# A change to a kernel

A Trainium2 kernel in raw Bass. Each change is traced through the code before it is run; then its result is given, and at the end why.

## The inputs

From the reference program:

~~~python
D_MODEL = 1024
BATCH = 1
SEQ = 512
DEPTH = 2
RMS_EPS = 1e-6
L2_EPS = 1e-6
CHUNK = 64
CONV_K = 4
GDN_HEADS = 4
GDN_DK = 128
GDN_DV = 128
HGRN_HEADS = 4
HGRN_DK = 128
HGRN_DV = 128
RET_HEADS = 4
RET_DK = D_MODEL // RET_HEADS
RET_DV = 2 * RET_DK
ROPE_BASE = 10000.0
N_GROUPS = 4
EXPERTS_PER_GROUP = 4
N_EXPERTS = N_GROUPS * EXPERTS_PER_GROUP
D_EXPERT = 256
TOP_K_INNER = 2
N_EVEN = (DEPTH + 1) // 2
N_ODD = DEPTH // 2
GDN_QK_W = GDN_HEADS * GDN_DK
GDN_V_W = GDN_HEADS * GDN_DV
GDN_CONV_W = 2 * GDN_QK_W + GDN_V_W
HGRN_K_W = HGRN_HEADS * HGRN_DK
HGRN_V_W = HGRN_HEADS * HGRN_DV
EVEN_SPLITS = (GDN_CONV_W, GDN_V_W, GDN_HEADS, GDN_HEADS, HGRN_K_W, HGRN_K_W, HGRN_V_W, HGRN_V_W)
EVEN_IN = sum(EVEN_SPLITS)
EVEN_MIX_W = GDN_V_W + HGRN_V_W
RET_QK_W = RET_HEADS * RET_DK
RET_V_W = RET_HEADS * RET_DV
ODD_SPLITS = (RET_QK_W, RET_QK_W, RET_V_W, RET_V_W)
ODD_IN = sum(ODD_SPLITS)
ODD_MIX_W = RET_V_W
kernel_name = 'hybrid_gdn_hgrn2_retnet_hmoe'
def setup_inputs(seed: int = 0) -> dict:
    key = jax.random.key(seed)
    ks = jax.random.split(key, 24)
    f32 = jnp.float32
    def normal(k, shape, scale):
        return scale * jax.random.normal(k, shape, f32)
    def gain(k, shape):
        return 1.0 + 0.02 * jax.random.normal(k, shape, f32)
    dt = jnp.exp(jax.random.uniform(ks[6], (N_EVEN, GDN_HEADS), f32, math.log(1e-3), math.log(1e-1)))
    return {
        'x': normal(ks[0], (BATCH, SEQ, D_MODEL), 1.0),
        'norm_mix_w': gain(ks[1], (DEPTH, D_MODEL)),
        'norm_ffn_w': gain(ks[2], (DEPTH, D_MODEL)),
        'even_w_in': normal(ks[3], (N_EVEN, D_MODEL, EVEN_IN), D_MODEL ** -0.5),
        'gdn_conv_w': normal(ks[4], (N_EVEN, CONV_K, GDN_CONV_W), CONV_K ** -0.5),
        'gdn_a_log': jnp.log(jax.random.uniform(ks[5], (N_EVEN, GDN_HEADS), f32, 1.0, 16.0)),
        'gdn_dt_bias': dt + jnp.log(-jnp.expm1(-dt)),
        'gdn_norm_w': gain(ks[7], (N_EVEN, GDN_DV)),
        'hgrn_lb_logits': normal(ks[8], (DEPTH + 1, HGRN_K_W), 0.1),
        'hgrn_norm_w': gain(ks[9], (N_EVEN, HGRN_DV)),
        'even_w_out': normal(ks[10], (N_EVEN, EVEN_MIX_W, D_MODEL), EVEN_MIX_W ** -0.5),
        'odd_w_in': normal(ks[11], (N_ODD, D_MODEL, ODD_IN), D_MODEL ** -0.5),
        'ret_norm_w': gain(ks[12], (N_ODD, RET_DV)),
        'odd_w_out': normal(ks[13], (N_ODD, ODD_MIX_W, D_MODEL), ODD_MIX_W ** -0.5),
        'router_c_w': normal(ks[14], (DEPTH, D_MODEL, N_GROUPS), D_MODEL ** -0.5),
        'router_c_b': normal(ks[15], (DEPTH, N_GROUPS), 0.01),
        'router_f_w': normal(ks[16], (DEPTH, D_MODEL, N_EXPERTS), D_MODEL ** -0.5),
        'router_f_b': normal(ks[17], (DEPTH, N_EXPERTS), 0.01),
        'moe_w_gate_up': normal(ks[18], (DEPTH, N_EXPERTS, D_MODEL, 2 * D_EXPERT), D_MODEL ** -0.5),
        'moe_w_down': normal(ks[19], (DEPTH, N_EXPERTS, D_EXPERT, D_MODEL), D_EXPERT ** -0.5),
        'final_norm_w': gain(ks[20], (D_MODEL,)),
    }
def setup_inputs(seed=0):
    import zlib
    import numpy as np
    out = dict(_drawn_inputs(seed))
    spreads = {}
    factors = {'hgrn_lb_logits': 8.0,
     'ret_norm_w': 4.38,
     'router_c_b': 4.778,
     'router_f_b': 4.415,
     'final_norm_w': 2.957}
    for name, (base, spread) in spreads.items():
        noise = np.random.default_rng([zlib.crc32(name.encode()), seed]).standard_normal(out[name].shape)
        drawn = base * np.exp(spread * noise) if base else spread * noise
        out[name] = jnp.asarray(drawn.astype(out[name].dtype))
    for name, factor in factors.items():
        out[name] = (out[name] * factor).astype(out[name].dtype)
    return out
~~~

## The kernel

This version passes the check below. Parts that the changes do not touch are left out, as marked.

~~~python
from contextlib import ExitStack
import concourse.bass as bass
from concourse import mybir
import numpy as np
F32 = mybir.dt.float32
F32R = mybir.dt.float32r
I32 = mybir.dt.int32
I8 = mybir.dt.int8
BF16 = mybir.dt.bfloat16
U32 = mybir.dt.uint32
ALU = mybir.AluOpType
ACT = mybir.ActivationFunctionType
# ... lines 13 to 16 left out
NT = SEQ // P
# ... lines 18 to 24 left out
NE = 16
# ... lines 26 to 33 left out
SLOT_TILES = NE + 7
# ... lines 35 to 238 left out
def build(nc, a, out):
    ctx = ExitStack()
    with ctx:
# ... lines 242 to 258 left out
        ident = sb("ident", [P, P])
# ... lines 260 to 266 left out
        with nc.sbuf_tensor("slot_token", [P, 1024], F32R) as tokens:
# ... lines 268 to 270 left out
        vnew = sb("vnew", [P, 512])
# ... lines 272 to 275 left out
        idx = sb("slot_rows", [P, 2, SLOT_TILES], I32)
        cur = sb("cur_rows", [P, 4], U32)
        eid = sb("overflow_expert", [1, 8], I32)
        ps = ctx.enter_context(nc.psum_tensor("ps", [P, 8, 512], F32))
# ... lines 280 to 335 left out
        expg = (Stmp[:, :], vnew[:, :])
# ... lines 337 to 365 left out
        rtemp = (S[:, :], vnew[:, :])
# ... lines 367 to 383 left out
        YP = [reg(at, 2048).rearrange("p (j d) -> p j d", j=2) for at in (12288, 14336, 2048, 4096)]
        no_rows = reg(15360, 1024)
        late_hi, late_lo = v3(rounded(9216, 2048), 2), v3(rounded(7168, 2048), 2)
        over_x, over_y = over_xt[:, :], over_yt[:, :]
        slot_token = [tokens[:, 512 * e:512 * e + 512] for e in range(2)]
# ... lines 389 to 393 left out
        def s_(name):
            if name not in SEM:
                SEM[name] = sem(name)
            return SEM[name]
# ... lines 398 to 504 left out
        def cols(T, w=P):
            return slice(T * w, T * w + w)
        def mm3(dst, lh, ll, rh, rl, first, last):
            nc.tensor.matmul(dst, lh, rh, start=first, stop=False)
            nc.tensor.matmul(dst, lh, rl, start=False, stop=False)
            return nc.tensor.matmul(dst, ll, rh, start=False, stop=last)
        NORM_W = [a["norm_mix_w"][0], a["norm_ffn_w"][0], a["norm_mix_w"][1], a["norm_ffn_w"][1], a["final_norm_w"]]
        def x_ready(n, T):
# ... lines 513 to 516 left out
            return s_(f"moe_added{n // 2 - 1}"), T + 1
# ... lines 518 to 540 left out
        iotas = reg(RO + 1366, 43 + SLOT_TILES + P)
        iota8, offs16, limits, past16 = iotas[:, 0:8], iotas[:, 8:24], iotas[:, 24:27], iotas[:, 27:43]
        iotaA, iotaB = iotas[:, 43:43 + SLOT_TILES], iotas[:, 43 + SLOT_TILES:43 + SLOT_TILES + P]
        tokv = reg(RO + 1560, 16)
        beaten_by = reg(RO + 1576, NE)
        hitA = v3(bf(RO + 1592, 8 * (SLOT_TILES - NE)), 8)
        hotA = v3(bf(RO + 1684, 16 * NE), 8)
        hotO = v3(bf(RO + 1812, 16 * (SLOT_TILES - NE)), 8)
        hotB = v3(bf(RO + 1868, 8 * P), 8)
        empty = bf(RO + 2500, 2 * NE)
        logits_at = ps[:, 0:2, 0:40].rearrange("p b (t c) -> p t b c", t=2)
        rows_at, over_at = ps[:, 7, 0:2 * NE], ps[:, 7, P:P + 2 * (SLOT_TILES - NE)]
        place_at = ps[:, 2, 64:144]
        rowf = reg(RO + 2530, SLOT_TILES)
        eidf = reg(RO + 2380, 8)
        cmp7 = reg(RO + 2388, 112)
        nw = reg(RO + 2554 + 8, KD)
# ... lines 558 to 564 stand in the diff
        def overflow_sp(sp, l):
            n = overflow_flag(sp, l)
            with sp.If(n > 0):
                with sp.Fori(0, 7) as j:
                    sp.wait_ge(s_(f"ov_stored{l}"), j + 1)
                    settle(sp)
                    e = sp.value_load(eid[0:1, bass.ds(j, 1)], min_val=0, max_val=NE - 1)
                    wg = a["moe_w_gate_up"][l].rearrange("e (p k) c -> p e (k c)", k=KD)[:, bass.ds(e, 1), :].squeeze(1)
                    wd = a["moe_w_down"][l].rearrange("e (k p) c -> p e k c", p=P)[:, bass.ds(e, 1), :, :].squeeze(1)
                    sp.dma_start(ovWg.rearrange("p k c -> p (k c)"), wg).then_inc(s_(f"ov_w{l}"), 16)
                    sp.dma_start(ovWd, wd).then_inc(s_(f"ov_w{l}"), 16)
        def settle(eng):
            eng.wait_ge(hi_done, 1)
        gate_cell = sb("gate_cell", [P, 1])
        block = ctx.enter_context(nc.Block())
        @block.sync
        def _(sp):
# ... lines 582 to 595 left out
            sp.dma_start(ident[:, :], a["c_ident"]).then_inc(s_("ident_loaded"), 16)
# ... lines 597 to 622 left out
            def load_early_rows(l):
# ... lines 624 to 628 left out
                sp.dma_start(YP[0][:, 0, :], src[0][:, 0, :]).then_inc(s_("yp_loaded0"), 16)
                sp.dma_start(YP[0][:, 1, :], src[0][:, 1, :]).then_inc(s_("yp_second0"), 16)
                for T in range(1, NT):
                    sp.dma_start(YP[T], src[T]).then_inc(s_(f"yp_loaded{T}"), 16)
# ... lines 633 to 657 left out
        def _(pool):
# ... lines 659 to 679 left out
            def moe(l):
# ... lines 681 to 750 left out
                with pool.If(n > 0):
# ... lines 752 to 755 left out
                    for T in range(NT):
                        pool.wait_ge(s_(f"yp_loaded{T}"), 16 * (l + 1))
# ... lines 758 to 817 left out
        def _(act):
            A = Line(act, "act")
            dense_reads = [0]
            def hi(i):
# ... lines 822 to 825 left out
                act.activation(columns_of(i, wh[:, i % NSPL, :, :]), raw_columns(i), ACT.Copy).then_inc(hi_done, 1)
# ... lines 827 to 829 left out
            def consts():
                act.wait_ge(s_("consts_loaded"), 16 * 10)
                A(act.activation(wba_h[:, :, :], wba_raw, ACT.Copy), s_("consts_split"))
                act.wait_ge(s_("lb_args"), 1)
                A(act.activation(lbt[:, 0:12], lbt[:, 0:12], ACT.Exp), s_("consts_split"))
            def square(n, T):
                act.wait_ge(*x_ready(n, T))
                A(act.activation(squares(n), X[:, T, :], ACT.Square, scale=DM ** -0.5, accum_out=ss[:, T:T + 1]), s_("norm_ss"))
            def transposed(n, T):
                for g in range(2):
                    name = ("hT", n, T, g)
                    tile_is_ready(act, name)
                    if n == 2:
                        for j in range(4):
                            k = 4 * g + j
                            A(act.activation(HTH[:, k, cols(T)], tile(name)[:, cols(j)], ACT.Copy, scale=nw1[:, k:k + 1]),
                              s_("hT_hi_made") if j == 3 else None)
                        continue
                    A(act.activation(HTH[:, 4 * g:4 * g + 4, cols(T)], v3(tile(name), 4), ACT.Copy), s_("hT_hi_made"))
# ... lines 849 to 872 left out
            def roots():
                act.wait_ge(s_("norm_r"), 8 + NT)
                for T in range(NT):
                    A(act.activation(rdiag[:, cols(T)], ident[:, :], ACT.Copy, scale=rs[:, T:T + 1]), s_("rs_diag"))
            def xT(l, half, T):
                name = ("xT", l, half, T)
                tile_is_ready(act, name)
                A.read(act.activation(hTf[:, 4 * half:4 * half + 4, cols(T)], v3(tile(name), 4), ACT.Copy), name)
            def outnorm(l, db):
# ... lines 882 to 899 left out
                A(act.activation(hrow(NT - 1), hrow(NT - 1), ACT.Copy, scale=rs[:, NT - 1:NT]))
# ... lines 901 to 907 left out
            def yT(l, kh, Ts):
# ... lines 909 to 913 left out
                for T in Ts:
                    for g in range(2):
                        name = ("yT", l, kh, T, g)
                        tile_is_ready(act, name)
                        scale = head_w[:, g:g + 1] if l == 0 else 1.0
                        A(act.activation(H[:, 4 * g:4 * g + 4, cols(T)], v3(tile(name), 4), ACT.Copy, scale=scale), s_("hT_hi_made"))
            def gates_act():
                act.wait_ge(s_("z_ready"), 1)
                A(act.activation(esp, esp, ACT.Exp, scale=-1.0), s_("gate_exp"))
                A(act.activation(alog, alog, ACT.Exp), s_("gate_exp"))
                A(act.activation(beta, beta, ACT.Tanh, scale=0.5), s_("gate_exp"))
# ... lines 925 to 928 left out
            def copy(name, dst):
                tile_is_ready(act, name)
                A.read(act.activation(dst, tile(name), ACT.Copy), name)
# ... lines 932 to 948 left out
            def w_keys(g):
                for n in range(2):
# ... lines 951 to 953 left out
                    A.read(act.activation(keys, tile(name).rearrange("p (h c s) -> p h c s", h=2, c=4), ACT.Copy), name)
            def scan_out(nm, c, c0):
                T, r, t = c // 2, half(c % 2), tile((nm, c))
                tile_is_ready(act, (nm, c))
                A(act.activation(Y0[r, T, c0:c0 + 256], t[half(0), 0:256], ACT.Copy, scale=DK ** -0.5))
                A.read(act.activation(Y0[r, T, c0 + 256:c0 + 512], t[half(1), 0:256], ACT.Copy, scale=DK ** -0.5), (nm, c))
            def onorm(w, Ts):
                act.wait_ge(s_("scan_done"), 1)
                for T in Ts:
# ... lines 963 to 968 left out
                    for h in range(NH):
                        A(act.activation(onsq[:, T % 2, cols(h)], y[:, cols(h)], ACT.Square, accum_out=oss[:, 4 * T + h:4 * T + h + 1]),
                          s_("o_sq"))
            def hstate():
                for T in range(NT):
                    tile_is_ready(act, ("kd", T))
                    A.read(act.activation(KDT[:, T, :], tile(("kd", T)), ACT.Copy), ("kd", T))
            def taps(db, t):
# ... lines 977 to 980 left out
                A(act.activation((QF if db == 0 else convolved)[:, t, :], src, ACT.Copy, scale=vec[:, 36 + n:37 + n]))
                A(act.activation(craw[:, t % 2, :], src, ACT.Copy), dense_read["act"])
            def evac(db, ts_=tuple(range(4))):
# ... lines 984 to 1004 left out
                elif which == "hf":
                    for t in range(4):
                        src = dense_tile(db, t)
                        A(act.activation(HK[:, t, :], src, ACT.Tanh, scale=0.5), rd)
# ... lines 1009 to 1012 left out
                elif which == "hi":
                    for t in range(4):
                        src = dense_tile(db, t)
                        A(act.activation(HI[:, t, :], src, ACT.Copy), rd)
# ... lines 1017 to 1025 left out
                elif kind == "odd_in":
                    nm, h = which
                    if nm in ("rq", "rk"):
                        half_of = rq_half if nm == "rq" else rk_half
                        for hh in range(2):
                            for c in range(2):
                                act.wait_ge(s_("rot_full"), 4 * rot_index(db) + 2 * hh + c + 1)
                                A(act.activation(half_of(hh, c, 0), rot_temp(hh, c), ACT.Copy), s_("rot_hi"))
                    elif nm == "rv":
                        if h > 0:
                            tile_is_ready(act, ("ro", h - 1, NT - 1))
                        for t in range(4):
                            src = dense_tile(db, t)
                            A(act.activation(rv_half(t, 0), src, ACT.Copy, scale=rs[:, t:t + 1]), s_("rv_hi"))
                    else:
                        act.wait_ge(s_("rot_ready"), 4 * (h // 2) + 4)
                        for t in range(4):
# ... lines 1043 to 1046 left out
                            A(act.activation(gt[:, t % 2, :], src, ACT.Silu, scale=rs[:, t:t + 1]), rd)
            def ro(h):
                for T in range(NT):
                    name = ("ro", h, T)
                    tile_is_ready(act, name)
                    A(act.activation(Y1[:, T, h * RDV:(h + 1) * RDV], tile(name), ACT.Copy))
# ... lines 1053 to 1055 left out
            def moe(l):
# ... lines 1057 to 1073 left out
                def expert(it, par):
                    E = it * 2 + (16 * l + par)
                    b = m + 4 + 6 * par
                    last = isinstance(it, int) and it == NE // 2 - 1
                    def hi_in(j):
                        n = b + j
                        act.wait_ge(raw_loaded[RAW_SLOTS[in_turn(n, it)]], raw_loaded_at(n, it))
                        act.wait_ge(used, it * 12 + (6 * NE * l + n - m - NSPL + 1))
                        act.activation(wh[:, n % NSPL, :, :], raw_at(in_turn(n, it)), ACT.Copy).then_inc(hi_done, 1)
                    act.wait_ge(s_("aT_ready"), E + 1)
                    act.activation(HTH[:, 4 + par, 0:256], ps[:, 6, 0:256], ACT.Copy).then_inc(s_("aT_hi"), 1)
                    n0 = 0
                    if not last or par == 0:
                        n0 = 4
                        for j in (3, 4, 5, 6):
                            hi_in(j)
                        silu(E + 1, 1 - par, it * 12 + (6 * NE * l + 6 * par + 8))
# ... lines 1091 to 1096 stand in the diff
                    act.wait_ge(s_("ysb_free"), E + 1)
                    if last:
                        act.wait_ge(s_("late_ready"), 64 * (l + 1))
                    for hf in range(2):
                        c = slice(512 * hf, 512 * hf + 512)
                        act.wait_ge(used, it * 12 + (6 * NE * l + 6 * par + 4 + n0 + hf + 1))
                        if last:
                            act.activation(late_hi[:, par, c], ps[:, 2 + hf, :], ACT.Copy, scale=w_slot[:, par:par + 1]).then_inc(s_("y_read"), 1)
                            continue
                        act.activation(ysb[:, par, c], ps[:, 2 + hf, :], ACT.Copy).then_inc(s_("y_read"), 1)
                        if hf == 0:
                            hi_in(8)
                for n in range(4):
                    expert(*divmod(n, 2))
# ... lines 1111 to 1122 left out
                with act.If(n > 0):
                    with act.Fori(0, 7) as j:
                        for g in range(2):
                            act.wait_ge(s_(f"ov_by_pe{l}"), j * 6 + (g + 1))
                            act.activation(hTf[:, 4 * g:4 * g + 4, 0:P], v3(ps[:, 4 + g, :], 4), ACT.Copy).then_inc(s_(f"ov_xTr{l}"), 1)
# ... lines 1128 to 1130 left out
                        act.activation(hTf[:, 0:2, P:2 * P], ps[:, 6, 0:256].rearrange("p (k n) -> p k n", k=2), ACT.Copy).then_inc(s_(f"ov_aTr{l}"), 1)
                        for hf in range(2):
                            act.wait_ge(s_(f"ov_by_pe{l}"), j * 6 + (hf + 5))
                            act.activation(over_y[:, 512 * hf:512 * hf + 512], ps[:, (1, 7)[hf], :], ACT.Copy).then_inc(s_(f"ov_y{l}"), 1)
                    act.wait_ge(s_(f"ov_stored{l}"), SLOT_TILES - NE + 1)
                    src = y2_dram[l].rearrange("(T p j) d -> T p j d", p=P, j=2)
                    for T in range(NT):
                        act.dma_start(YP[T], src[T]).then_inc(s_(f"ov_w{l}"), 16)
            def xT_hi(l, e, par):
                for g in range(2):
                    act.wait_ge(s_("xT_ready"), e * 2 + (32 * l + g + 1))
                    act.activation(HTH[:, 2 * par + g, :], ps[:, 4 + g, :], ACT.Copy).then_inc(s_("xT_hi"), 1)
# ... lines 1143 to 1228 left out
        def _(dve):
# ... lines 1230 to 1249 left out
            def combine(l, T, j):
                dve.wait_ge(s_("yp_second0" if T == 0 and j == 1 else f"yp_loaded{T}"), 16 * (l + 1))
                D(stt(X[:, T, :], YP[T][:, j, :], w_early[:, 2 * T + j:2 * T + j + 1], X[:, T, :], ALU.mult, ALU.add))
            def late_low(l, e, hf):
# ... lines 1254 to 1256 left out
                stt(late_lo[:, e, c], ps[:, 2 + hf, :], w_slot[:, e:e + 1], late_hi[:, e, c].bitcast(F32), ALU.mult, ALU.subtract)\
                    .then_inc(s_("late_low_made"), 1)
            def add_late(l, T):
                dve.wait_ge(s_("late_rows"), 4 * l + T + 1)
                b = late_banks(l, T)
                D(tt(v3(X[:, T, :], 2), v3(X[:, T, :], 2), ps[:, b:b + 2, :], ALU.add), s_(f"moe_added{l}"))
            def norm(n):
                if n in (2, 4):
                    l = n // 2 - 1
                    combine(l, 0, 0)
                    combine(l, 0, 1)
                    late_low(l, 1, 0)
                    late_low(l, 1, 1)
                    combine(l, 1, 0)
                    add_late(l, 0)
                    combine(l, 1, 1)
                    add_late(l, 1)
                if n == 2:
                    dve.wait_ge(s_("wb_loaded"), 32)
                    lo_tiles(("hT", n, 0), 0)
                    for i in range(4):
                        lo(first_piece(10) + i)
                    for T in range(1, NT):
                        if T + 1 < NT:
                            combine(0, T + 1, 0)
                            combine(0, T + 1, 1)
                            add_late(0, T + 1)
                        lo_tiles(("hT", n, T), T)
                    return
                if n == 4:
                    def last(T):
                        dve.wait_ge(s_("norm_r"), 16 + T + 1)
# ... lines 1289 to 1296 stand in the diff
                    dve.wait_ge(s_("norm_r"), 16 + 4)
                    for hf in range(2):
                        c = slice(512 * hf, 512 * hf + 512)
                        D(stt(fin(3)[:, c], X[:, 3, c], rs[:, 3:4], wb(4)[:, c], ALU.mult, ALU.mult), s_("fin_dve"))
                    return
                def scale(T):
                    dve.wait_ge(s_("norm_r"), T + 1)
                    D(stt(htok(0)[:, T, :], X[:, T, :], rs[:, T:T + 1], wb(0), ALU.mult, ALU.mult), s_("h_ready"))
                dve.wait_ge(s_("wb0_loaded"), 16)
                scale(0)
                scale(1)
                lo_tiles(("hT", n, 0), 0)
                scale(2)
                lo_tiles(("hT", n, 1), 1)
                scale(3)
# ... lines 1312 to 1322 left out
            def outnorm(l, db):
# ... lines 1324 to 1351 left out
                D.read(dve.tensor_copy(hTf[:, 4:8, cols(NT - 1)], v3(tile(name), 4)), name)
                slots(l, 0)
            def lo_tiles(name, T):
                for g in range(2):
                    nm = name + (g,)
                    dve.wait_ge(s_("hT_hi_made"), hT_hi_count(nm))
                    hi, lo = (x[:, 4 * g:4 * g + 4, cols(T)] for x in ((HTH2, HTL2) if name[0:3] == ("yT", 1, 0) else (HTH, HTL)))
                    if name[0:2] == ("hT", 2):
                        for j in range(4):
                            k = 4 * g + j
                            ins = stt(lo[:, j, :], tile(nm)[:, cols(j)], nw1[:, k:k + 1], hi[:, j, :].bitcast(F32), ALU.mult, ALU.subtract)
# ... lines 1363 to 1426 left out
            def gq(g):
                for n in range(2):
                    tile_is_read(dve, ("gq", g, n))
                    e, q = v3(expg[n], 2), QF[:, 2 * n:2 * n + 2, cols(g, 256)]
# ... lines 1431 to 1447 left out
            def scan(c):
# ... lines 1449 to 1451 left out
                D.read(tt(vnew[:, 0:256], VT[:, T, o], tile(("sv", c))[:, 0:256], ALU.subtract), ("sv", c))
# ... lines 1453 to 1663 left out
            def overflow_hot():
                n7 = SLOT_TILES - NE
                D(ts(slotB, slots_u, P - 1, None, ALU.bitwise_and))
                D(ts(slotA, slots_u, 7, None, ALU.logical_shift_right))
                D(tt(hitA, iotaA[:, NE:SLOT_TILES].unsqueeze(1).broadcast_to([P, 8, n7]), slotA.unsqueeze(2).broadcast_to([P, 8, n7]), ALU.is_equal))
# ... lines 1669 to 1673 left out
            def overflow_rows(l):
                dve.wait_ge(s_("r_rows"), 2 * l + 2)
                slot_rows(over_at, slice(NE, SLOT_TILES), None)
# ... lines 1677 to 1681 left out
            def pair_weights(l):
# ... lines 1683 to 1691 left out
                D(ts(w_early, slotB, LAST // 2, None, ALU.not_equal))
                D(tt(w_early, w_early, w12, ALU.mult))
                D(tt(token_at, idx[:, 0, LAST:NE].unsqueeze(2).broadcast_to([P, 2, NT]),
                     offs16[:, 0:NT].unsqueeze(1).broadcast_to([P, 2, NT]), ALU.subtract))
            def slot_tokens():
                for e in range(2):
                    D(tt(v3(slot_token[e], NT), iotaB.unsqueeze(1).broadcast_to([P, NT, P]),
# ... lines 1699 to 1703 left out
            def moe(l):
# ... lines 1705 to 1725 left out
                def expert(it, par):
                    E = it * 2 + (16 * l + par)
                    b = m + 4 + 6 * par
                    last = isinstance(it, int) and it == NE // 2 - 1
# ... lines 1730 to 1732 left out
                    if not last or par == 0:
# ... lines 1734 to 1736 left out
                        if not last:
                            xT_lo(l, it * 2 + (par + 2), par)
                        lo_in(b + 7, it)
                        if not last:
                            lo_in(b + 8, it)
                    if last:
# ... lines 1743 to 1753 left out
                with dve.If(n > 0):
# ... lines 1755 to 1757 left out
                    dve.wait_ge(s_(f"ov_w{l}"), 32 * (SLOT_TILES - NE) + 16 * NT)
# ... lines 1759 to 1830 left out
        def _(pe):
            mm = nc.tensor.matmul
# ... lines 1833 to 1840 left out
            def four(name, f):
                t = open_tile(name)
                for h in range(NH):
                    ins = f(t[:, cols(h)], h)
                done(ins)
            def keep_busy(count):
                for _ in range(count):
                    mm(ps[:, 0, 0:5 * CH], ident[:, :], gm.rearrange("p m t -> p (m t)"), start=True, stop=True)
            def stay_warm(count):
                for _ in range(count):
                    mm(ps[:, 3, :], zeros[:, 0:P], zeros, start=True, stop=True)
            def piece0(hf, blocks):
                if hf == 0 and blocks[0] == 0:
                    pe.wait_ge(hi_done, 1)
                    wait_lo(pe, 0)
                if blocks[0] == 0:
                    hT_ready(0, 2 * hf + 1)
                c = slice(256 * hf, 256 * hf + 256)
                for t in blocks:
                    for k in range(2):
                        ins = mm3(ps[:, t, c], wh[:, 0, k, cols(t)], wl[:, 0, k, cols(t)], HTH[:, k, c], HTL[:, k, c], hf == 0 and k == 0, False)
                return ins
# ... lines 1863 to 1876 stand in the diff
                if n == 2:
                    late_rows(0, 0)
                    late_rows(0, 1)
                for T in range(NT):
                    if n == 2 and T == 1:
                        late_rows(0, 2)
                    if n == 2:
                        pe.wait_ge(*x_ready(n, T))
                    else:
                        pe.wait_ge(s_("h_ready"), h_count(n, T))
                    row = X[:, T, :] if n == 2 else htok(n)[:, T, :]
                    for g in range(2):
                        t = open_tile(("hT", n, T, g))
                        for j in range(4):
                            k = 4 * g + j
                            ins = tr(t[:, cols(j)], row[:, k:DM:KD], ident[:, :])
# ... lines 1893 to 1911 left out
            def roots():
                pe.wait_ge(s_("rs_diag"), NT)
                t = open_tile("roots")
                for T in range(NT):
                    ins = mm(t[:, cols(T)], onec.broadcast_to([P, P]), rdiag[:, cols(T)], start=True, stop=True)
                done(ins)
            def rawT(l, half, T):
                pe.wait_ge(dense_read["dve"], evac_count((8, 24)[l] + half, T))
                t = open_tile(("xT", l, half, T))
                for j in range(4):
                    c = 512 * half + P * j
                    ins = tr(t[:, cols(j)], X[:, T, c:c + P], ident[:, :])
                done(ins)
            def outnorm(l, db):
                def finish(t, kps=(2, 3)):
                    for kp in kps:
# ... lines 1928 to 1931 left out
                        for k2 in range(2):
                            k = 2 * kp + k2
                            ins = mm3(ps[:, t, :], HTH[:, k, cols(t)], HTL[:, k, cols(t)], wh[:, i % NSPL, k2, :], wl[:, i % NSPL, k2, :],
# ... lines 1935 to 1939 left out
                def logits(T, halves_of_row=(0, 1)):
                    for hf in halves_of_row:
                        if hf == 1:
                            tile_is_read(pe, ("xT", l, 1, T))
                        for k in range(4 * hf, 4 * hf + 4):
                            ins = mm(logits_at[:, T // 2, T % 2, :], hTf[:, k, cols(T)], rw[:, k, :], start=k == 0, stop=k == KD - 1)
# ... lines 1946 to 1964 left out
            def places(l, G):
                c = slice(32 * G, 32 + 48 * G)
                pe.wait_ge(s_("r_any"), 2 * l + G + 1)
                mm(place_at[:, c], Lst_b, any80[:, c], start=True, stop=False)
                for T in range(2 * G + 1 + G):
# ... lines 1970 to 1973 left out
                    ins = mm(v3(place_at[:, after], n), ones_b, held, start=False, stop=T == 2 * G + G)
                ins.then_inc(s_("r_pos"), 1)
            def yT(l, kh, Ts):
                for T in Ts:
# ... lines 1978 to 1981 left out
                    for g in range(2):
                        t = open_tile(("yT", l, kh, T, g))
                        for j in range(4):
                            c = (4 * g + j) * P
                            src = Y0[:, T, c:c + P] if l == 0 else Y1[:, T, kh * DM + c:kh * DM + c + P]
                            ins = tr(t[:, cols(j)], src, ident[:, :])
# ... lines 1988 to 1994 left out
            def ba_by_token():
                tile_is_read(pe, "ba")
                t = open_tile("ba_tok")
                for c in range(NC):
                    for n in range(2):
                        ins = mm(t[half(n), 8 * c:8 * c + 8], baT[:, CH * c:CH * c + CH], ident[0:8, 0:8], start=True, stop=True)
                done(ins)
            def hT_ready(db, t=NT - 1):
                last = {0: ("hT", 0), 8: ("yT", 0, 0), 10: ("hT", 2), 22: ("yT", 1, 0), 24: ("yT", 1, 1)}.get(db)
                if last:
                    tile_is_read(pe, last + (t, 1))
            def rows(db, t, kps=(0, 1, 2, 3)):
                hT_ready(db, t)
                pe.wait_ge(dense_read[evac_engine(db - 1)], evac_count(db - 1, t))
                for kp in kps:
# ... lines 2010 to 2013 left out
                    for k2 in range(2):
                        k = 2 * kp + k2
                        ins = mm3(ps[:, t, :], HTH[:, k, cols(t)], HTL[:, k, cols(t)], wh[:, i % NSPL, k2, :], wl[:, i % NSPL, k2, :],
# ... lines 2017 to 2021 left out
            def piece(db, kp, part=tuple(range(NT))):
# ... lines 2023 to 2032 left out
                for t in part:
# ... lines 2034 to 2036 left out
                    for k2 in range(2):
                        k = 2 * kp + k2
                        first, last = kp == 0 and k2 == 0, kp == 3 and k2 == 1
                        if feature:
                            ins = mm3(ps[:, t, :], wh[:, sl, k2, cols(t)], wl[:, sl, k2, cols(t)], HTH[:, k, :], HTL[:, k, :], first, last)
                        else:
                            ins = mm3(ps[:, t, :], H[:, k, cols(t)], L[:, k, cols(t)], wh[:, sl, k2, :], wl[:, sl, k2, :], first, last)
# ... lines 2044 to 2047 left out
            def tok(nm, T):
# ... lines 2049 to 2052 left out
                for cc in range(2):
                    for hh in range(2):
                        o = 256 * cc + P * hh
                        ins = tr(t[:, o:o + P], src[:, hh, 2 * T + cc, :], ident[:, :])
                done(ins)
            def nq():
                pe.wait_ge(s_("sq_made"), 4)
                t = open_tile("nq")
                for T in range(NT):
                    for h in range(NH):
                        for n in range(2):
                            o = P * T + CH * n
                            ins = mm(t[half(n), 4 * T + h:4 * T + h + 1], QS[:, h, o:o + CH], onec, start=True, stop=True)
                done(ins)
            def nk():
                pe.wait_ge(s_("sq_made"), 8)
                t = open_tile("nk")
                for c in range(NC):
                    for hh in range(2):
                        for n in range(2):
                            ins = mm(t[half(n), 2 * c + hh:2 * c + hh + 1], KS[:, 2 * n + hh, CH * c:CH * c + CH], onec, start=True, stop=True)
                done(ins)
            def gates():
                pe.wait_ge(s_("g_ready"), 2)
                done(mm(open_tile("gc")[:, 0:16], U[:, :], gg, start=True, stop=True))
# ... lines 2078 to 2085 left out
            def prod(name, lh, rh):
                blocks(name, lambda o, b, n: mm(o, of_block(lh, b, n), of_block(rh, b, n), start=True, stop=True))
            def turned(name, x):
                blocks(name, lambda o, b, n: mm(o, of_block(x, b, n), ident[half(n), half(n)], start=True, stop=True))
            def arg(g):
                pe.wait_ge(s_("v_made"), g + 1)
                blocks(("arg", g), lambda o, b, n: mm(o, of_block(V_[g], b, n), gm[half(n), 0, :], start=True, stop=True))
            def keys(name, g):
                def one(o, b, n):
                    h, c = 2 * n + b % 2, CH * (4 * g + b // 2)
                    rhs = key_chunk(h, c // CH) if name == "KK" else QF[:, h, c:c + CH]
                    return mm(o, key_chunk(h, c // CH), rhs, start=True, stop=True)
                blocks((name, g), one)
            def gq(g):
                pe.wait_ge(s_("vq_made"), g + 1)
                t = [open_tile(("gq", g, n)) for n in range(2)]
                for n in range(2):
                    by_head = VQ[g][half(n), :].rearrange("p (c h t) -> p h c t", c=4, h=2)
                    done(mm(t[n].rearrange("p (h c t) -> p h c t", h=2, c=4), onec[half(n), :].broadcast_to([CH, P]), by_head, start=True, stop=True))
# ... lines 2105 to 2141 left out
            def u(T):
# ... lines 2143 to 2146 left out
                for cc in range(2):
                    for hh in range(2):
                        for n in range(2):
                            o = 256 * cc + P * hh
                            ins = mm(t[half(n), o:o + P], of_block(W[g], 4 * (T % 2) + 2 * cc + hh, n), VT[half(n), T, o:o + P], start=True, stop=True)
                done(ins)
            def w_keys(g):
# ... lines 2154 to 2156 left out
                for c in range(4):
                    for hh in range(2):
                        for n in range(2):
                            o, s = 256 * (c % 2) + P * hh, 256 * hh + CH * c
                            ins = mm(t[n][:, s:s + CH], KT[half(n), 2 * g + c // 2, o:o + P], of_block(T3e[g], 2 * c + hh, n), start=True, stop=True)
                            if c == 3 and hh == 1:
                                done(ins)
            def scan(c):
# ... lines 2165 to 2171 left out
                for hh in range(2):
                    for n in range(2):
                        ins = mm(t[half(n), cols(hh)], key_chunk(2 * n + hh, c), S[:, cols(2 * n + hh)], start=True, stop=True)
                done(ins)
                t = open_tile(("so", c))
                for hh in range(2):
                    for n in range(2):
                        mm(t[half(n), cols(hh)], QF[:, 2 * n + hh, tc], S[:, cols(2 * n + hh)], start=hh == 0, stop=False)
                tile_is_read(pe, ("sv", c))
                for hh in range(2):
                    for n in range(2):
                        ins = mm(t[half(n), cols(hh)], of_block(AT0[:, g, :], 2 * (c % 4) + hh, n), vnew[half(n), cols(hh)], start=False, stop=hh == 1)
# ... lines 2184 to 2187 left out
                for hh in range(2):
                    for n in range(2):
                        o = 256 * (c % 2) + P * hh
                        ins = mm(t[n][:, cols(hh)], KT[half(n), T, o:o + P], vnew[half(n), cols(hh)], start=True, stop=True)
                        if hh == 1:
                            done(ins)
            def hgrn(step):
                def by_chunk(name, pr, s=None):
                    w = CH if s is None else CH // 2
                    t = open_tile(name)
                    for T in (2 * pr, 2 * pr + 1):
                        for h in range(NH):
                            for c in range(2):
# ... lines 2201 to 2205 left out
                                ins = mm(dst, HK[:, h, tc], rhs, start=True, stop=True)
# ... lines 2207 to 2217 left out
                elif step[0] == "hstate":
                    for T in range(NT):
                        pe.wait_ge(s_("lv_made"), level_made(len(LEVELS), T // 2))
                        four(("kd", T), lambda o, h: tr(o, HK[:, h, cols(T)], ident[:, :]))
            def hscan(c):
# ... lines 2223 to 2227 left out
                for hh in range(2):
                    for n in range(2):
                        h = 2 * n + hh
                        mm(t[half(n), cols(hh)], HAT[r, T, h, :], HI[r, T, cols(h)], start=hh == 0, stop=False)
                if c > 0:
                    tile_is_read(pe, ("hs", c - 1))
                for hh in range(2):
                    for n in range(2):
                        h = 2 * n + hh
                        ins = mm(t[half(n), cols(hh)], HG[:, h, tc], S[:, cols(h)], start=False, stop=hh == 1)
# ... lines 2238 to 2242 left out
                for h in range(NH):
                    for n, m in enumerate(made):
                        ins = mm(t[n][:, cols(h)], KDT[half(m % 2), m // 2, cols(h)], HI[half(m % 2), m // 2, cols(h)], start=True, stop=True)
                        if h == NH - 1:
                            done(ins)
            def score(h):
                pe.wait_ge(s_("rot_ready"), 4 * (h // 2) + 3 + h % 2)
                for J in range(NT):
                    t = open_tile(("sc", h, J))
                    o = t[:, 0:SEQ - P * J]
                    for c in range(2):
                        k, q = ([f(h % 2, c, low) for low in range(2)] for f in (rk_half, rq_half))
                        ins = mm3(o, k[0][:, cols(J)], k[1][:, cols(J)], q[0][:, P * J:SEQ], q[1][:, P * J:SEQ], c == 0, c == 1)
                    done(ins)
            def ro(h):
                b = [b for b, x in enumerate(BLOCKS) if x[1] == ("rv", h)][0]
                pe.wait_ge(dense_read[evac_engine(b)], evac_count(b, 3))
                for T in range(NT):
                    t = open_tile(("ro", h, T))
                    tile_is_read(pe, ("sc", h, T))
                    for J in range(T + 1):
                        a_, v = ([f(J, low) for low in range(2)] for f in (rat_half, rv_half))
                        ins = mm3(t, a_[0][:, cols(T - J)], a_[1][:, cols(T - J)], v[0], v[1], J == 0, J == T)
                    done(ins)
            def xT(l, e, par, loads):
                pe.wait_ge(s_(f"xg_loaded{par}"), loads)
                for g in range(2):
                    pe.wait_ge(s_("xT_lo"), e * 2 + (32 * l + g + 1))
                    for j in range(4):
                        ins = tr(ps[:, 4 + g, cols(j)], xg[:, par, 4 * g + j:DM:KD], ident[:, :])
                    ins.then_inc(s_("xT_ready"), 1)
            def warm(n):
                for _ in range(n):
                    mm(ps[:, 3, :], HTH[:, 7, 0:P], HTH[:, 6, :], start=True, stop=True)
            def slots_to_rows(dst, token, nobody, hot):
                mm(dst, ones_b, nobody, start=True, stop=False)
                for n in range(8):
                    if n % 4 == 0:
                        pe.wait_ge(s_("r_hot"), hot + n // 4 + 1)
                    ins = mm(dst, hotB[:, n, :], token[:, n, :], start=False, stop=n == 7)
                return ins
            def moe(l):
# ... lines 2285 to 2297 left out
                def gate_up(par, j, n, it=0):
                    sl = split_ready(n, it)
                    for k2 in range(2):
                        k = 2 * j + k2
                        a_ = 2 * par + k // 4
                        ins = mm3(ps[:, par, :], HTH[:, a_, cols(k % 4)], HTL[:, a_, cols(k % 4)], wh[:, sl, k2, :], wl[:, sl, k2, :],
# ... lines 2304 to 2317 left out
                slots_to_rows(over_at, hotO, empty[:, 2 * NE - SLOT_TILES:SLOT_TILES], 4 * l + 2).then_inc(s_("r_rows"), 1)
                def expert(it, par):
                    E = it * 2 + (16 * l + par)
                    b = m + 4 + 6 * par
                    last = isinstance(it, int)
                    pe.wait_ge(s_("act_done"), E + 3)
                    pe.wait_ge(s_("aT_lo"), E + 1)
                    for k in range(2):
                        ins = tr(ps[:, 6, cols(k)], aact[:, par, cols(k)], ident[:, :])
                    ins.then_inc(s_("aT_ready"), 1)
                    n0 = 0
                    if not last or par == 0:
# ... lines 2330 to 2333 left out
                        if not last:
                            xT(l, it * 2 + (par + 2), par, it * 16 + (base + 16))
                    pe.wait_ge(s_("aT_lo"), E + 2)
                    for hf in range(2):
                        sl = split_ready(b + n0 + hf, it)
                        pe.wait_ge(s_("y_read"), E * 2 + (hf + 1))
                        if last and par == 1:
                            pe.wait_ge(s_("late_low_made"), 4 * l + hf + 1)
                        for k in range(2):
                            ins = mm3(ps[:, 2 + hf, :], HTH[:, 4 + par, cols(k)], HTL[:, 4 + par, cols(k)], wh[:, sl, k, :], wl[:, sl, k, :],
# ... lines 2344 to 2351 left out
                with pe.If(n > 0):
                    pe.wait_ge(s_("xT_lo"), 32 * (l + 1) + 2)
                    with pe.Fori(0, 7) as j:
                        pe.wait_ge(s_(f"ov_x{l}"), j * 16 + 16)
                        pe.wait_ge(s_(f"ov_w{l}"), j * 32 + 32)
                        for g in range(2):
                            for q in range(4):
                                ins = tr(ps[:, 4 + g, cols(q)], over_x[:, 4 * g + q:DM:KD], ident[:, :])
                            ins.then_inc(s_(f"ov_by_pe{l}"), 1)
                        pe.wait_ge(s_(f"ov_xTr{l}"), j * 2 + 2)
                        for k in range(KD):
                            ins = mm(ps[:, 0, :], hTf[:, k, 0:P], ovWg[:, k, :], start=k == 0, stop=k == KD - 1)
                        ins.then_inc(s_(f"ov_by_pe{l}"), 1)
                        pe.wait_ge(s_(f"ov_act{l}"), j + 1)
                        for k in range(2):
                            ins = tr(ps[:, 6, cols(k)], aact[:, 0, cols(k)], ident[:, :])
                        ins.then_inc(s_(f"ov_by_pe{l}"), 1)
                        pe.wait_ge(s_(f"ov_aTr{l}"), j + 1)
                        for hf in range(2):
                            for k in range(2):
# ... lines 2372 to 2377 stand in the diff
            for step in SCHEDULE:
                k = step[0]
                if k == "consts":
                    pe.wait_ge(s_("consts_loaded"), 16 * 10)
                    done(tr(open_tile("vec")[:, 0:60], raw_vec[0:60, :], ident[0:60, 0:60]))
                elif k == "norm" and step[1] < 4:
                    norm(step[1])
                elif k == "norm":
                    for T in range(NT):
                        late_rows(1, T)
                elif k == "xT":
                    for T in step[3]:
                        rawT(step[1], step[2], T)
                elif k == "outnorm":
# ... lines 2392 to 2451 left out
def shape_constants():
# ... lines 2453 to 2459 left out
    T, j = np.arange(NT), np.arange(2)
# ... lines 2461 to 2465 left out
    row = np.concatenate([np.arange(8), P * e, P * np.arange(1, 4), P * (NE - 1 - e), np.arange(SLOT_TILES), i])
# ... lines 2467 to 2495 left out
~~~

## The check

Each version is built for the chip and then run in the instruction-level simulator with its race detector on. The run must end, and the outputs must be finite and agree with the reference within bounds. A version can fail by a data race, a semaphore race, a deadlock, NaN or inf, wrong values, a read of memory that it has not written, or a refusal by the build. The simulator fills memory that was never written with NaN and refuses most reads of bytes that still belong to an earlier tile.

## Change 1, to the kernel above

~~~diff
--- before.py
+++ after.py
@@ -558,7 +558,9 @@
         w12 = small[:, 404:412]
         w_early, w_slot, token_at = small[:, 420:428], small[:, 428:430], v3(small[:, 430:438], 2)
         def late_banks(l, T):
-            return 0 if T == 0 or (l == 1 and T == 2) else 2
+            return 2 * T if l == 1 else 2 * min(T, 1)
+        def pair_diagonal(T, j):
+            return vnew[:, cols(2 * (T - 2) + j)]
         def overflow_flag(eng, l):
             eng.wait_ge(s_("slots_known"), l + 1)
             return eng.value_load(eid[0:1, 7:8], min_val=0, max_val=7)
@@ -1091,6 +1093,11 @@
                         if not last:
                             xT_hi(l, it * 2 + (par + 2), par)
                         hi_in(7)
+                    if l == 1 and last and par == 1:
+                        for T in (2, 3):
+                            for j in range(2):
+                                n = 2 * T + j
+                                act.activation(pair_diagonal(T, j), ident[:, :], ACT.Copy, scale=w_early[:, n:n + 1]).then_inc(s_("pair_diagonals"), 1)
                     if last and par == 1:
                         hi(m + 6 * NE)
                         hi(m + 6 * NE + 1)
@@ -1289,8 +1296,6 @@
                         D(stt(fin(T), X[:, T, :], rs[:, T:T + 1], wb(4), ALU.mult, ALU.mult), s_("fin_dve"))
                     dve.wait_ge(s_("wb_loaded"), 64)
                     for T in (2, 3):
-                        for j in range(2):
-                            combine(1, T, j)
                         add_late(1, T)
                         last(T - 2)
                     last(2)
@@ -1863,14 +1868,21 @@
             def late_rows(l, T):
                 if T == 0:
                     pe.wait_ge(s_("slot_token_made"), 2 * (l + 1))
-                elif T > 1:
-                    pe.wait_ge(s_(f"moe_added{l}"), T - l)
+                elif T > 1 and l == 0:
+                    pe.wait_ge(s_(f"moe_added{l}"), T)
                 b = late_banks(l, T)
+                by_pe = l == 1 and T > 1
+                if by_pe:
+                    pe.wait_ge(s_("pair_diagonals"), 2 * (T - 1))
+                    pe.wait_ge(s_(f"yp_loaded{T}"), 16 * (l + 1))
+                    for j in range(2):
+                        for hf in range(2):
+                            mm(ps[:, b + hf, :], pair_diagonal(T, j), YP[T][:, j, 512 * hf:512 * hf + 512], start=j == 0, stop=False)
                 for e in range(2):
                     pe.wait_ge(s_("late_low_made"), 4 * l + 2 * e + 2)
                     for hf in range(2):
                         c = slice(512 * hf, 512 * hf + 512)
-                        mm(ps[:, b + hf, :], slot_token[e][:, cols(T)], late_hi[:, e, c], start=e == 0, stop=False)
+                        mm(ps[:, b + hf, :], slot_token[e][:, cols(T)], late_hi[:, e, c], start=e == 0 and not by_pe, stop=False)
                         ins = mm(ps[:, b + hf, :], slot_token[e][:, cols(T)], late_lo[:, e, c], start=False, stop=e == 1)
                 ins.then_inc(s_("late_rows"), 1)
             def norm(n):
@@ -2372,6 +2384,7 @@
                                 ins = mm(ps[:, (1, 7)[hf], :], hTf[:, k, P:2 * P], ovWd[:, k, 512 * hf:512 * hf + 512], start=k == 0, stop=k == 1)
                             ins.then_inc(s_(f"ov_by_pe{l}"), 1)
                     pe.wait_ge(s_(f"ov_y{l}"), 2 * (SLOT_TILES - NE))
+                    pe.wait_ge(s_(f"ov_w{l}"), 32 * (SLOT_TILES - NE) + 16 * NT)
             pe.wait_ge(s_("zeros_set"), 2)
             stay_warm(14)
             pe.wait_ge(s_("ident_loaded"), 16)
~~~

### Trace

1. Hunks in order.
 - (a) `late_banks`: l=1 gives base banks 0, 2, 4, 6; l=0 gives 0, 2, 2, 2. `pair_diagonal(T, j)` names 128-column blocks of `vnew` [P, 512].
 - (b) ACT, in `expert` for l=1, last, par 1: four diagonals from `ident` and `w_early`, semaphore `pair_diagonals`.
 - (c) DVE `norm(4)`: `combine(1, T, j)` is removed for T=2, 3.
 - (d) PE `late_rows`: the `moe_added` wait stays only for l=0. For l=1, T>1, four matmuls from `vnew` and `YP[T]` are added, and `start` changes.
 - (e) PE overflow block: a wait on `ov_w{l}` is added.

2. Bank arithmetic. The old l=0 values were 0, 2, 2, 2 and the new `2 * min(T, 1)` gives the same. For l=1, `b:b + 2` covers 0-1, 2-3, 4-5, 6-7, all inside the eight banks. `add_late` takes b from the same function, so writer and reader agree.

3. Does l=1 still need the removed `moe_added` wait? It protected banks 0-1 at T=2 until `add_late(1, 0)` had read them, and banks 2-3 at T=3. Each T now owns its banks, so nothing is reused within this phase. For l=0, T=2 waits 2 and T=3 waits 3, as `T - l` gave. That removal is consistent.

4. Do earlier users still hold banks 4-7?
 - Banks 4-5 hold the `xT` transposes, read by ACT `xT_hi` and then by DVE for `xT_lo`. The next PE use requires `xT_lo`, and expert 15's gate product needs the low half.
 - Bank 6 holds the `aT` transposes. In the last expert PE waits `aT_lo >= E + 2` after raising `aT_ready`. The first wait, `E + 1`, shows an offset of one, so `E + 2` is this expert's low half, made against the HTH copy that ACT announces by `aT_hi`. Both readers are then done.
 - Bank 7 holds `rows_at` and `over_at`, read by DVE `slot_rows`. The call for `rows_at` and the place of `overflow_rows` are left out; the rows are needed for the expert gathers, and DVE's later `late_low_made` follows them if they stand before the expert loop.

5. Overflow path, same banks. ACT reads 4+g, then 6, then (1, 7). PE ends with `ov_y{l} >= 2 * 7 = 14`, ACT's last reads. The Trainium skill describes the ScalarE queue as strict FIFO, and the increments are attached to the copies, so count 14 covers those before it. Bank 7 is released.

6. ACT's diagonals. T=2 writes columns 0-127 and 128-255; T=3 writes 256-383 and 384-511. That fills `vnew` exactly. Weight index `n = 2 * T + j` runs 4, 5, 6, 7, the index the removed `combine` used. `n` is local to `expert`, so the overflow flag in the outer function is untouched. `last` is true only for the static it=7, so there is one pass and four increments. Input and output are [P, P] fp32 in SBUF with a [P, 1] scale, a legal form already used by `rdiag`.

7. Is `w_early` complete when ACT reads it? It is written by DVE in `pair_weights`; formerly only DVE read it, so this is a new cross-engine read without its own wait. ACT has passed `aT_ready >= E + 1`; before that increment PE passed `aT_lo >= E + 1`, a DVE increment for expert 14. DVE work preceding that is ordered. `pair_weights` uses the routing scratch `slotB` and makes `token_at` for the slot tokens, which points to the routing phase, but its call line is left out. No printed line places it later.

8. Who else holds `vnew`? The printed users are `expg[1]`, `rtemp[1]` and the scan. All belong to the even mixer or the odd blocks before MoE 1. PE's reads of scan values precede its `aT_ready`; the rotary users feed `rot_hi` and the later odd blocks. No printed MoE line writes `vnew`.

9. PE counts. At T=2 the wait is `pair_diagonals >= 2`; ACT's first two increments are T=2's j=0, 1. At T=3 it is 4. Only l=1 increments, so no layer factor is missing. `yp_loaded{T} >= 32` is two loads of 16, one per layer. The load of T=2, 3 is a single DMA for both j in `load_early_rows`, so both halves have landed; `yp_second0` concerns T=0 only.

10. Overflow reload of `YP`. ACT reloads four tiles on `ov_w{l}` after `ov_stored{l} >= 8`. The total is 7 × 32 + 4 × 16 = 288, and the added PE wait is 32 × 7 + 16 × 4 = 288, the full total. Partial DMA completions cannot meet it. Could it deadlock? ACT's reload needs the stored count, which follows `ov_y`, raised by ACT after PE's products, already issued; nothing in that chain waits for `late_rows`. It closes.

11. Accumulation. Banks b and b+1 each get `start=True` at j=0, then `start=False` at j=1. Late e=0 has `start=e == 0 and not by_pe` = False, so it adds. The last low product at e=1 has `stop=True`. Each matmul writes 512 fp32 columns, one bank. The stationary operand is diagonal, so its transpose is itself and the product is w·Y per token. Both new operands are plain fp32 storage, as in `ps[:, 0, :], hTf, ovWg`. The late products are F32R; both kinds write fp32 into PSUM.

12. Can a zero weight times a bad row now spread? A matmul would turn one NaN in `YP` into NaN in that column for every token. The old `combine` multiplied the same row by the same zero, which would already have put NaN in X. In a passing kernel those rows are finite; their magnitude does not matter against exact zeros.

13. Removed DVE work. With `combine` went DVE's `yp_loaded2/3` waits; PE now has them. `add_late(1, 2)` waits `late_rows >= 4 + 2 + 1 = 7` and T=3 waits 8, matching PE's sequence. X therefore gets both early terms and late terms before `moe_added1`. `last(0)` follows `add_late(1, 2)`, so even if `fin(0)` lies over `YP[2]`, PE has read it. `YP[3]` could not have been under `fin(0)` before either, since `combine(1, 3, j)` came after `last(0)`.

14. Other bank users during the final norm: `square(4, T)` writes `squares(4)`, whose location is left out. Were it in banks 4-7, ACT writing for T=0 would meet PE writing for T=2. No printed line says so.

15. Weighing. Counts, banks, weights, start flags and the overflow reload all agree, and each moved wait has a replacement. The riskiest new access is ACT's read of `w_early`, closed by the `aT_lo` then `aT_ready` chain provided `pair_weights` stands before the last experts. Next is the unseen home of `squares(4)`. A hidden clash would appear as a data race; the printed lines point to a pass.

Verdict before the run: it passes the check (chance of passing: 77 in 100).

### Result

The version passed the check. It also gave the right result on a Trainium2 chip.

## Why change 1 passed

A near version deadlocked:

~~~text
DeadlockException: Deadlock detected!
simulate(): machine quiescent with 10 timeline(s) still parked — deadlock:
  The program has branches, so an instruction said to be still to come may never run.
  Core 0: PE is stuck at I-12160 (EventSemaphore, just before kernel.py:1880): pair_diagonals (Sem222) is 4 and must be >= 6. Everything found on this core that adds to it has run; ACT I-3642 (Activation, kernel.py:1100) is the last in program order.
  Core 0: PL is stuck at I-1596 (TensorScalarPtr, kernel.py:678): norm_ss (Sem153) is 19 and must be >= 20. ACT I-3711 (Activation, kernel.py:839) would add 1, but ACT is stuck at it.
[cut]
~~~

From that version to this one:

~~~diff
--- before.py
+++ after.py
@@ -1874,5 +1874,5 @@
                 by_pe = l == 1 and T > 1
                 if by_pe:
-                    pe.wait_ge(s_("pair_diagonals"), 2 * T)
+                    pe.wait_ge(s_("pair_diagonals"), 2 * (T - 1))
                     pe.wait_ge(s_(f"yp_loaded{T}"), 16 * (l + 1))
                     for j in range(2):
~~~

The easiest place to break is the count on `pair_diagonals`. ACT raises it under `if l == 1 and last and par == 1`, once for each of `T in (2, 3)` and `j in range(2)`. That is four increments in the whole run: 1 and 2 for T=2, 3 and 4 for T=3. PE waits with `2 * (T - 1)`: 2 at T=2 and 4 at T=3. Each wait is met exactly when that tile's two diagonals are written.

The near version waited for `2 * T`. At T=2 that asks for 4, which is still reachable. At T=3 it asks for 6, and the message says `pair_diagonals (Sem222) is 4 and must be >= 6`, with everything that adds to it already run. PE then never issues the T=3 matmuls. By the code, the eighth `late_rows` increment is missing, so `add_late(1, 3)` on DVE cannot run. The likely rest of the chain is ACT's `square` for tile 3 waiting in `x_ready`, which leaves `norm_ss` at 19 of 20 for PL.

The rule comes from the code and the message: a wait may not exceed the increments that have arrived or can still arrive. The banks hold too. `2 * T` gives 0, 2, 4, 6 for l=1, so no bank pair is reused among the four tiles and the old `moe_added` wait is not needed there.

The trace in hindsight. Step 9 decided it: it set waits of 2 and 4 against four increments, with no layer factor, and that is the line on which the near version failed. Steps 2, 3 and 11 cover the banks and start flags correctly.



Steps 4, 7 and 14 rested on left-out lines: the call of `slot_rows` for `rows_at`, the places of `overflow_rows` and `pair_weights`, and the home of `squares(4)`. The clean run settles that none of these gave a race in the simulator. The chip run gave the right result, but does not by itself prove each order. Whether the check's inputs entered the overflow branch is not printed.

To carry over. When work moves to another engine behind a new semaphore used in one layer only, list the increments in issue order and evaluate the wait expression at the first and the last tile; an offset that is harmless at the first can exceed the total at the last.
